# A change to a kernel

A Trainium2 kernel in raw Bass. Each change is traced through the code before it is run; then its result is given, and at the end why.

## The inputs

From the reference program:

~~~python
D_MODEL = 1024
BATCH = 1
SEQ = 2048
DEPTH = 2
CHUNK = 64
D_MIX = D_MODEL
HEAD_DIM = 64
ATT_WIDTH = D_MIX // 2
ATT_HEADS = ATT_WIDTH // HEAD_DIM
ATT_KV_HEADS = ATT_HEADS // 4
ATT_GROUP = ATT_HEADS // ATT_KV_HEADS
KV_WIDTH = ATT_KV_HEADS * HEAD_DIM
WINDOW = 128
WINDOW_CHUNKS = WINDOW // CHUNK
POOL_WIDTH = D_MIX // 4
POOL_WINDOWS = (2, 4, 8, 16)
POOL_GROUPS = len(POOL_WINDOWS)
POOL_GROUP_DIM = POOL_WIDTH // POOL_GROUPS
RET_WIDTH = D_MIX // 4
RET_HEADS = RET_WIDTH // HEAD_DIM
ROPE_BASE = 10000.0
IN_SIZES = (ATT_WIDTH, KV_WIDTH, KV_WIDTH, POOL_WIDTH, RET_WIDTH, RET_WIDTH, RET_WIDTH, RET_WIDTH)
D_IN = sum(IN_SIZES)
IN_SPLITS = [int(s) for s in np.cumsum(IN_SIZES)[:-1]]
N_EXPERTS = 32
N_EXPERT_GROUPS = 8
EXPERTS_PER_GROUP = N_EXPERTS // N_EXPERT_GROUPS
TOP_K = 2
D_EXPERT = D_MODEL // 2
EPS = 1e-6
kernel_name = "hybrid_swa_pool_retention_grouped_moe"
_drawn_inputs = setup_inputs
def setup_inputs(seed: int = 0) -> dict:
    key = jax.random.key(seed)
    ks = jax.random.split(key, 16)
    f32 = jnp.float32
    n = lambda k, shape, sc: jax.random.normal(k, shape, f32) * sc
    return {
        "x": n(ks[0], (BATCH, SEQ, D_MODEL), 1.0),
        "norm_mix": 1.0 + n(ks[1], (DEPTH, D_MODEL), 0.1),
        "w_in": n(ks[2], (DEPTH, D_MODEL, D_IN), D_MODEL ** -0.5),
        "q_norm": 1.0 + n(ks[3], (DEPTH, HEAD_DIM), 0.1),
        "k_norm": 1.0 + n(ks[4], (DEPTH, HEAD_DIM), 0.1),
        "sinks": n(ks[5], (DEPTH, ATT_HEADS), 0.5),
        "pool_w": n(ks[6], (DEPTH, POOL_GROUPS, POOL_GROUP_DIM, POOL_GROUP_DIM), POOL_GROUP_DIM ** -0.5),
        "pool_scale": 1.0 + n(ks[7], (DEPTH, POOL_WIDTH), 0.1),
        "w_out": n(ks[8], (DEPTH, D_MIX, D_MODEL), 0.5 * D_MIX ** -0.5),
        "norm_ffn": 1.0 + n(ks[9], (DEPTH, D_MODEL), 0.1),
        "router_w": n(ks[10], (D_MODEL, N_EXPERTS), D_MODEL ** -0.5),
        "router_b": n(ks[11], (N_EXPERTS,), 0.01),
        "w_gate": n(ks[12], (DEPTH, N_EXPERTS, D_MODEL, D_EXPERT), D_MODEL ** -0.5),
        "w_up": n(ks[13], (DEPTH, N_EXPERTS, D_MODEL, D_EXPERT), D_MODEL ** -0.5),
        "w_down": n(ks[14], (DEPTH, N_EXPERTS, D_EXPERT, D_MODEL), 0.5 * D_EXPERT ** -0.5),
    }
def setup_inputs(seed=0):
    import zlib
    import numpy as np
    out = dict(_drawn_inputs(seed))
    spreads = {}
    factors = {'sinks': 6.636}
    for name, (base, spread) in spreads.items():
        noise = np.random.default_rng([zlib.crc32(name.encode()), seed]).standard_normal(out[name].shape)
        drawn = base * np.exp(spread * noise) if base else spread * noise
        out[name] = __import__('jax').numpy.asarray(drawn.astype(out[name].dtype))
    for name, factor in factors.items():
        out[name] = (out[name] * factor).astype(out[name].dtype)
    return out
~~~

## The kernel

This version passes the check below. Parts that the changes do not touch are left out, as marked.

~~~python
from contextlib import ExitStack
import numpy as np
import concourse.bass as bass
from concourse import mybir
P = 128
SEQ, D, DEPTH = 2048, 1024, 2
TILES = SEQ // P
DC = D // P
DIN = 2048
HD = 64
QW, KVW, UW, RW = 512, 128, 256, 256
Q0, K0, V0 = 0, QW, QW + KVW
# ... lines 13 to 15 left out
NE, DE = 32, 512
FC = DE // P
NT = 168
NT1 = NT - P
WIDTHS = (112, 128, 144, NT)
ROUNDS = -(-SEQ // NT)
STRIDE = ROUNDS * NT
# ... lines 23 to 33 stand in the diff
CONSTS = {}
_at = 0
for _name, _n in (("ident", P), ("before", P), ("ones", P), ("causal", P), ("pool_cur", 4 * P),
                  ("pool_first", 4 * P), ("pool_prev", 4 * P), ("gamma", 128), ("rev8", 8),
                  ("rev32", 32), ("slot0", 32), ("thr", ROUNDS), ("token", 1)):
# ... lines 39 to 41 left out
def constant_arrays():
    c = np.zeros((P, NCONST), np.float64)
    def put(name, a):
        at, n = CONSTS[name]
        c[:, at:at + n] = np.asarray(a, np.float64).reshape(P, n)
# ... lines 47 to 51 left out
    cur, first, prev = (np.zeros((P, 4, P)) for _ in range(3))
    for n, w in enumerate(WINDOWS):
        band = (j - i >= 0) & (j - i < w)
        cur[:, n] = band / w - (i == j)
# ... lines 56 to 72 left out
    at = (np.arange(SEQ) % P + 1)[:, None]
    scale = np.concatenate([gamma[None] ** at, gamma[None] ** -at * HD ** -0.5], 1)
# ... lines 75 to 79 left out
def small_parameters(norm_mix, norm_ffn, q_norm, k_norm, sinks, pool_w, pool_scale, router_w, router_b):
# ... lines 81 to 85 left out
    router = np.broadcast_to(router_w.reshape(DC, P, NE).transpose(1, 0, 2).reshape(1, P, DC * NE), (DEPTH, P, DC * NE))
    bias = np.broadcast_to(router_b.reshape(1, 1, NE), (DEPTH, P, NE))
# ... lines 88 to 90 left out
def program(nc, x, small, w_in, w_out, w_gate, w_up, w_down, consts_d, rot_d, pads_d, out):
    hrows = nc.dram_tensor("hrows", (SEQ + PADS, D), F32).ap()
    table = nc.dram_tensor("table", (NE * STRIDE, 2), I32).ap()
    with ExitStack() as ctx:
        def sb(name, cols, dt=F32):
            return ctx.enter_context(nc.sbuf_tensor(name, [P, cols], dt))
        def sem(name):
            return ctx.enter_context(nc.semaphore(name))
        bank = [ctx.enter_context(nc.psum_tensor(f"bank{i}", [P, 512], F32)) for i in range(8)]
        bA, bB, bC, bD, bE, bF, bIP0, bIP1 = bank
        bIP = [bIP0, bIP1]
        cst = sb("cst", NCONST)
        def const(name, p0=0, p1=P):
            at, n = CONSTS[name]
            return cst[p0:p1, at:at + n]
        ident, before, ones, causal = (const(n) for n in ("ident", "before", "ones", "causal"))
# ... lines 107 to 116 stand in the diff
        pw = par[:, 26:154].rearrange("p (j e) -> p j e", j=2)
        pscale = par[:, 154:156]
        rw = par[:, 156:412].rearrange("p (d e) -> p d e", d=DC)
        rb = par[:, 412:444]
        qgs = sb("qgs", 1)
        base = sb("base", 32)
        count = sb("count", 4)
        rounds = sb("rounds", 1, I32)
        tab0 = sb("tab0", 64, I32)
        tab1 = sb("tab1", 64, I32)
        counts = sb("counts", 32, I32)
        cur = [sb(f"cur{b}", 4, I32) for b in range(2)]
        rows_in = [sb(f"rows_in{b}", 2, I32) for b in range(2)]
# ... lines 130 to 186 stand in the diff
        proj_psum, proj_ready = sem("proj_psum"), sem("proj_ready")
        qk_ready, rope_ready, pe_qkrT = sem("qk_ready"), sem("rope_ready"), sem("pe_qkrT")
        qkT_ready, rT_ready, pe_scores = sem("qkT_ready"), sem("rT_ready"), sem("pe_scores")
        neg_max, exp_done, probs_ready = sem("neg_max"), sem("exp_done"), sem("probs_ready")
        inner_ready, pe_h2T, h2T_ready, pe_router = sem("inner_ready"), sem("pe_h2T"), sem("h2T_ready"), sem("pe_router")
        pe_ykv, kvd_read, ysq_ready, z_ready = sem("pe_ykv"), sem("kvd_read"), sem("ysq_ready"), sem("z_ready")
        exp_gate, silu_ready, yc_ready = sem("exp_gate"), sem("silu_ready"), sem("yc_ready")
        pe_pT, pT_ready, pe_lin, pool_ready = sem("pe_pT"), sem("pT_ready"), sem("pe_lin"), sem("pool_ready")
        pe_ycT, ycT_ready, pe_pv, attn_ready = sem("pe_ycT"), sem("ycT_ready"), sem("pe_pv"), sem("attn_ready")
        vw_ready = sem("vw_ready")
        pe_oproj, x_new = sem("pe_oproj"), sem("x_new")
        sumsq_2, h2n_ready = sem("sumsq_2"), sem("h2n_ready")
        exp_router, picks_ready, pe_rank = sem("exp_router"), sem("picks_ready"), sem("pe_rank")
        rank_read = sem("rank_read")
        slots_ready = sem("slots_ready")
        passed = sem("passed")
# ... lines 203 to 208 stand in the diff
        x_adds = sem("x_adds")
        targets_ready = sem("targets_ready")
        block = ctx.enter_context(nc.Block())
        def gu_at(f, k, w):
            n = 2 * f + k
            return (bC, bD, bE)[n // 3][:, (n % 3) * NT:(n % 3) * NT + w]
        def wait_alone(e, s, value):
            e.wait_ge(s, value)
            e.sem_inc(passed, 1)
# ... lines 218 to 227 left out
        def has_next(s):
            return not isinstance(s, int) or s < TILES - 1
# ... lines 230 to 235 left out
        def half_count(l, s, b):
            if isinstance(s, int):
# ... lines 238 to 242 left out
        def rows(t):
            return bass.ds(t * P, P)
        @block.sync
        def _(e):
# ... lines 247 to 249 left out
            with e.Fori(0, DEPTH) as l:
                h0 = e.snap(halves)
                def load_x(dst, full, t):
                    with e.If(l == 0):
                        e.dma_start(dst, x[rows(t), :]).then_inc(full, 16)
                    with e.Else():
                        e.dma_start(dst, out[rows(t), :]).then_inc(full, 16)
                def load_par():
                    e.dma_start(par[:, :], small[bass.ds(l, 1)].rearrange("o p n -> p (o n)")).then_inc(par_full, 16)
# ... lines 259 to 265 stand in the diff
                wait_alone(e, down_done, h0 * 2 + 2)
                with e.If(l == 0):
                    wait_alone(e, x_adds, 1)
                    for k in range(PADS // P):
                        e.dma_start(hrows[SEQ + k * P:SEQ + (k + 1) * P, :], h2n).then_inc(pad_rows, 16)
                        e.dma_start(out[SEQ + k * P:SEQ + (k + 1) * P, :], h2n).then_inc(pad_rows, 16)
                with e.Else():
                    load_par()
                    wait_alone(e, x_adds, h0 * 2 + 1)
                    e.dma_start(xf[0], out[rows(0), :]).then_inc(xf_full[0], 16)
                e.dma_start(win[:, 3], w_in[bass.ds(l, 1), :, 1536:2048].rearrange(
                    "o (d p) c -> p (o d) c", p=P)).then_inc(win_full[3], 16)
                def rest():
                    e.dma_start(wout[:, :, :], w_out[bass.ds(l, 1)].rearrange(
                        "o (d p) c -> p (o d) c", p=P)).then_inc(wout_full, 16)
                    e.dma_start(table.rearrange("(p n) k -> p (n k)", p=P),
                                pads_d.rearrange("(p n) k -> p (n k)", p=P)).then_inc(table_clear, 16)
                def step(s, b, front, back, tail):
                    t0 = l * TILES + s
                    if tail:
                        wait_alone(e, h2n_ready, t0 - 1)
# ... lines 287 to 293 stand in the diff
                        e.dma_start(rt[b].rearrange("p n h d -> p (n h d)"), rot_d[rows(s), :]).then_inc(rt_full[b], 16)
                        if back:
                            wait_alone(e, hn_ready, t0)
                        if has_next(s):
                            load_x(xf[1 - b], xf_full[1 - b], s + 1)
                        if tail:
                            wait_alone(e, x_stored, (t0 - 1) * 16)
                        load_x(xr[b], xr_full[b], s)
                    if front and not back:
                        rest()
# ... lines 304 to 321 stand in the diff
                with e.Fori(0, R) as r:
                    h = e.snap(halves)
                    wait_alone(e, x_adds, h * 2 + 1)
                    def expert(i, half, b):
                        n = h * 2 + i
                        slot = i * STRIDE + r * NT
                        wait_alone(e, gu_done, n * 2 + 2)
                        e.dma_start(tab0[:, :].rearrange("p (e k) -> p e k", k=2)[:, bass.ds(i, 1)].rearrange("p o k -> p (o k)"),
                                    table[bass.ds(slot, P), :]).then_inc(tab_full[b], 16)
                        e.dma_start(tab1[0:NT1, :].rearrange("p (e k) -> p e k", k=2)[:, bass.ds(i, 1)].rearrange("p o k -> p (o k)"),
# ... lines 332 to 341 stand in the diff
            e.wait_ge(x_stored, DEPTH * TILES * 16)
            e.wait_ge(h_stored, DEPTH * TILES * 16)
            e.wait_ge(table_clear, DEPTH * 16)
            e.wait_ge(pad_rows, PADS // P * 32)
        @block.gpsimd
# ... lines 347 to 354 stand in the diff
            e.reg_mov(halves, 0)
            with e.Fori(0, DEPTH) as l:
                wait_alone(e, table_clear, (l + 1) * 16)
                def step(s, b, front, back, tail):
                    t0 = l * TILES + s
                    o = 1 - b
                    if back:
                        wait_alone(e, silu_ready, t0)
                        wait_alone(e, z_ready, t0)
                        e.tensor_tensor(yc.rearrange("p (j a e) -> p a j e", j=2, a=2), z,
                                        sg.rearrange("p (j a e) -> p a j e", j=2, a=2), ALU.mult).then_inc(yc_ready, 1)
                    if tail:
                        wait_alone(e, slots_ready, t0 - 1)
                        for k in range(2):
                            e.indirect_dma_start(
                                table, bass.IndirectOffsetOnAxis(ap=sloti[b][:, k:k + 1].bitcast(U32), axis=0),
                                pay[b][:, 2 * k:2 * k + 2], None).then_inc(slots_written, 16)
                    if front:
                        wait_alone(e, proj_ready, t0 * 4 + 3)
                        wait_alone(e, rt_full[b], half_count(l, s, b))
                        src = proj[b][:, RQ0:RQ0 + 512].rearrange("p (h k d) -> p h k d", h=8, k=2)
                        dst = rk.rearrange("p (h k d) -> p h k d", h=8, k=2)
# ... lines 377 to 387 left out
                        e.tensor_copy(upv[b][96:128, :], proj[b][96:128, U0:U0 + UW]).then_inc(rope_ready, 1)
# ... lines 389 to 393 left out
                        e.tensor_copy(v0w[o][64:128, :], proj[b][64:128, V0:V0 + KVW]).then_inc(vw_ready, 1)
                        e.drain()
                    if tail:
                        wait_alone(e, slots_written, (t0 - 1) * 32)
                        e.nop().then_inc(slots_free, 1)
# ... lines 399 to 403 left out
                with e.Fori(0, R):
# ... lines 405 to 407 left out
                    def gather(i, half, b):
                        wait_alone(e, tab_full[b], (h + half + 1) * 32)
# ... lines 410 to 414 left out
                        e.indirect_dma_start(xg[0:NT1, 1, :], None, hrows, bass.IndirectOffsetOnAxis(
                            ap=rows_in[b][0:NT1, 1:2].bitcast(U32), axis=0)).then_inc(gathered, 16)
# ... lines 417 to 419 left out
                    def add(n, b, following=None):
                        wait_alone(e, y_read, n * 4 + 1)
# ... lines 422 to 430 left out
                        e.drain().then_inc(x_adds, 1)
# ... lines 432 to 448 left out
        def _(e):
# ... lines 450 to 454 left out
            with e.Fori(0, DEPTH) as l:
                e.wait_ge(par_full, (l + 1) * 16)
                def sumsq_front(s, b):
                    e.wait_ge(xf_full[b], half_count(l, s, b))
                    a(squares, xf[b], ACT.Square, accum_out=stat[:, 0:1]).then_inc(sumsq_f, 1)
                sumsq_front(0, 0)
                def step(s, b, front, back, tail):
                    t0 = l * TILES + s
                    o = 1 - b
                    if back:
# ... lines 465 to 468 left out
                        a(kTr[:, :, o, :], bD[:, 0:256].rearrange("p (g n) -> p g n", g=2), ACT.Copy,
                          scale=kg).then_inc(qkT_ready, 1)
                        e.wait_ge(proj_ready, t0 * 4)
                        a(eg, proj[o][:, RG0:RG0 + RW], ACT.Exp, scale=-1.0).then_inc(exp_gate, 1)
                    if front:
# ... lines 474 to 477 left out
                        a(proj[b][:, 0:512], bIP0[:, :], ACT.Copy).then_inc(proj_ready, 1)
                    if back:
                        e.wait_ge(neg_max, t0)
                        for k in range(2):
                            for g in range(4):
                                n = 4 * k + g
                                a(pr[:, k, g], (bC, bD)[k][:, g * P:(g + 1) * P], ACT.Exp, bias=stat[:, 16 + n:17 + n],
                                  scale=1.0, accum_out=stat[:, 24 + n:25 + n])
                        a(stat[:, 40:48], stat[:, 32:40], ACT.Exp).then_inc(exp_done, 1)
                    if front:
                        e.wait_ge(proj_psum, t0 * 4 + 2)
                        a(proj[b][:, 512:1024], bIP1[:, :], ACT.Copy).then_inc(proj_ready, 1)
                    if tail:
                        e.wait_ge(pe_router, t0 - 1)
                        a(es, bA[:, 0:32], ACT.Exp, scale=-1.0).then_inc(exp_router, 1)
# ... lines 493 to 497 left out
                    if front:
                        e.wait_ge(proj_psum, t0 * 4 + 3)
                        a(proj[b][:, 1024:1536], bIP0[:, :], ACT.Copy).then_inc(proj_ready, 1)
                    if back:
                        e.wait_ge(pe_pT, t0)
                        for k in range(2):
                            a(prT[:, k].rearrange("p g n -> p (g n)"), (bC, bD)[k][:, :], ACT.Copy)
                        e.drain().then_inc(pT_ready, 1)
                        e.wait_ge(pe_lin, t0)
                        for j in range(2):
                            a(mixT[:, 4 + j], bB[:, j * P:(j + 1) * P], ACT.Copy, scale=pscale[:, j:j + 1])
                        e.drain().then_inc(pool_ready, 1)
                    if front:
                        e.wait_ge(proj_psum, t0 * 4 + 4)
                        a(proj[b][:, 1536:2048], bIP1[:, :], ACT.Copy).then_inc(proj_ready, 1)
                    if back:
                        e.wait_ge(pe_pv, t0)
                        a(mixT[:, 0:4].rearrange("p j n -> p (j n)"), bF[:, :], ACT.Copy).then_inc(attn_ready, 1)
                        e.wait_ge(x_new, t0 * 2)
                        a(squares, xr[o], ACT.Square, accum_out=stat[:, 4:5]).then_inc(sumsq_2, 1)
                steps(e, step)
# ... lines 519 to 549 stand in the diff
        def _(e):
            v = nc.vector
            e.nop().then_inc(rank_read, 1)
            e.nop().then_inc(slots_free, 2)
# ... lines 554 to 559 stand in the diff
                w = dst.shape[1]
                val, y, t = newton[:, 0:w], newton[:, 16:16 + w], newton[:, 32:32 + w]
                v.tensor_scalar(val, src, 1.0 / n, EPS, ALU.mult, ALU.add)
                e.drain()
                v.tensor_scalar(t.bitcast(I32), val.bitcast(I32), 1, None, ALU.logical_shift_right)
                e.drain()
                v.tensor_scalar(y.bitcast(I32), t.bitcast(I32), -1.0, float(0x5f3759df), ALU.mult, ALU.add)
                e.drain()
                for k in range(3):
                    v.tensor_tensor(t, y, y, ALU.mult)
                    e.drain()
                    v.scalar_tensor_tensor(out=t, in0=t, scalar=-0.5, in1=val, op0=ALU.mult, op1=ALU.mult)
                    e.drain()
                    v.scalar_tensor_tensor(out=dst if k == 2 else y, in0=t, scalar=1.5, in1=y, op0=ALU.add, op1=ALU.mult)
                    e.drain()
            def bc(ap, shape):
                return ap.to_broadcast(shape)
            def norm_front(l, s):
                e.wait_ge(sumsq_f, l * TILES + s + 1)
                rstd(stat[:, 1:2], stat[:, 0:1], D)
            e.wait_ge(consts_full, 16)
            with e.Fori(0, DEPTH) as l:
# ... lines 582 to 586 left out
                def hn_of(s, b):
                    norm_front(l, s)
                    v.tensor_scalar(hn, xf[b], stat[:, 1:2], None, ALU.mult).then_inc(hn_ready, 1)
# ... lines 590 to 595 left out
                e.wait_ge(x_adds, e.snap(halves) * 2 + 1)
                hn_of(0, 0)
                def step(s, b, front, back, tail):
# ... lines 599 to 602 left out
                    if back:
                        e.wait_ge(pe_qkrT, t0)
                        v.tensor_copy(rT.rearrange("p j n -> p (j n)"), bE[:, :]).then_inc(rT_ready, 1)
# ... lines 606 to 631 left out
                    if back:
# ... lines 633 to 637 left out
                        v.tensor_tensor(sg, eg, proj[o][:, RG0:RG0 + RW], ALU.mult).then_inc(silu_ready, 1)
# ... lines 639 to 643 left out
                        v.tensor_tensor(pr.rearrange("p a g n -> p (a g) n"), pr.rearrange("p a g n -> p (a g) n"),
                                        bc(stat[:, 24:32].unsqueeze(2), [P, 8, P]), ALU.mult).then_inc(probs_ready, 1)
# ... lines 646 to 660 left out
                    if back:
                        e.wait_ge(pe_ycT, t0)
                        v.tensor_copy(mixT[:, 6:8].rearrange("p j n -> p (j n)"), bE[:, 0:256]).then_inc(ycT_ready, 1)
# ... lines 664 to 683 left out
                    if back:
                        for k in range(2):
# ... lines 686 to 689 left out
                            v.tensor_tensor(xr[o][:, cols], xr[o][:, cols], bIP[k][:, :], ALU.add).then_inc(x_new, 1)
# ... lines 691 to 698 left out
                        v.tensor_scalar(h2n, xr[o], stat[:, 5:6], None, ALU.mult).then_inc(h2n_ready, 1)
# ... lines 700 to 708 left out
                def route(l, s, b):
# ... lines 710 to 738 left out
                    v.tensor_tensor(pick, oh1, oh2, ALU.add).then_inc(picks_ready, 1)
# ... lines 740 to 747 left out
                def place(l, s, b):
# ... lines 749 to 759 left out
                    v.tensor_tensor_reduce(junk, oh1, slots, 1.0, 0.0, ALU.mult, ALU.add, slotf[:, 0:1])
                    e.drain()
                    v.tensor_tensor_reduce(junk, oh2, slots, 1.0, 0.0, ALU.mult, ALU.add, slotf[:, 1:2])
                    e.drain().then_inc(rank_read, 1)
                    v.tensor_copy(sloti[b][:, :], slotf).then_inc(slots_ready, 1)
                v.tensor_copy(tok[:, :], bc(const("token"), [P, 2]))
                e.drain()
                steps(e, step)
                v.tensor_tensor(base[:, :], base[:, :], const("slot0"), ALU.subtract)
# ... lines 769 to 772 left out
                v.tensor_scalar(junk[:, 0:ROUNDS], const("thr"), count[:, 0:1], None, ALU.is_lt)
                e.drain()
                v.tensor_reduce(count[:, 1:2], junk[:, 0:ROUNDS], X, ALU.add)
                e.drain()
                v.tensor_copy(rounds[:, :], count[:, 1:2]).then_inc(rounds_ready, 1)
                R = read_rounds(e, l)
                with e.Fori(0, R):
                    h = e.snap(halves)
# ... lines 781 to 800 stand in the diff
        def _(e):
            halves = e.alloc_register("pe_halves")
            e.reg_mov(halves, 0)
            mm = nc.tensor.matmul
            def tr(dst, src, m=P):
                return nc.tensor.transpose(dst, src, ident[0:m, 0:m])
            e.wait_ge(consts_full, 16)
            with e.Fori(0, DEPTH) as l:
                e.wait_ge(y_read, e.snap(halves) * 8 + 1)
                e.wait_ge(par_full, (l + 1) * 16)
                def step(s, b, front, back, tail):
                    t0 = l * TILES + s
                    o = 1 - b
                    first = isinstance(s, int) and s == 1
                    def chunk(n, part=(0, DC)):
# ... lines 816 to 853 left out
                    if back:
                        e.wait_ge(qkT_ready, t0)
                        for g in range(2):
                            for c in range(2):
                                for a in range(2):
                                    ph = slice(64 * a, 64 * a + 64)
                                    q = qT[ph, g, c].rearrange("p j n -> p (j n)")
                                    at = (2 * g + c) * P
                                    dst = (bC, bD)[a]
# ... lines 863 to 886 left out
                    if back:
# ... lines 888 to 893 left out
                        for g in range(4):
                            ph = slice(64 * (g % 2), 64 * (g % 2) + 64)
                            dst = bB[ph, 256 + P * (g // 2):256 + P * (g // 2) + P]
# ... lines 897 to 905 left out
                        for a in range(2):
                            for j in range(2):
                                ph = slice(64 * a, 64 * a + 64)
                                dst = (bE, bF)[a][:, 64 * j:64 * j + 64]
# ... lines 910 to 930 left out
                    if back:
                        e.wait_ge(pT_ready, t0)
                        e.wait_ge(vw_ready, t0)
                        for a in range(2):
                            ph = slice(64 * a, 64 * a + 64)
                            for g in range(2):
                                for c in range(2):
                                    val = (v0w[o] if c == 0 else proj[o][:, V0:V0 + KVW])[:, 64 * g:64 * g + 64]
                                    dst = bF[ph, :].rearrange("p (j n) -> p j n", j=4)[:, 2 * g:2 * g + 2, 64 * c:64 * c + 64]
                                    i = mm(dst, val, prT[:, a, 2 * g + c], start=True, stop=True)
                        i.then_inc(pe_pv, 1)
                    if tail:
                        e.wait_ge(picks_ready, t0 - 1)
                        mm(bA[:, 32:64], before, pick, start=True, stop=True)
                        mm(bA[:, 64:96], ones, pick, start=True, stop=True).then_inc(pe_rank, 1)
# ... lines 946 to 970 left out
                with e.Fori(0, R) as r:
                    h = e.snap(halves)
                    seen = e.snap(r * NT)
                    def x_in(n, first, ks=range(4)):
                        if ks[0] == 0:
                            e.wait_ge(gathered, (n + 1) * 32)
                        for k in ks:
                            if k < 2 and not first:
                                e.wait_ge(y_read, (n - 1) * 4 + k)
                            if k >= 2:
                                e.wait_ge(xT_read, n * 4 + k - 1)
                            for j in range(2):
                                d = 2 * k + j
                                at = (bA, bB)[k % 2][:, j * NT:j * NT + NT]
                                tr(at[:, 0:P], xg[:, 0, d * P:(d + 1) * P])
                                i = tr(at[:, P:NT], xg[0:NT1, 1, d * P:(d + 1) * P], NT1)
                            i.then_inc(pe_xT, 1)
                    def y_out(n, ks=range(4)):
                        if ks[0] == 0:
                            e.wait_ge(yT_ready, n)
                        for k in ks:
                            if k >= 2:
                                wait_alone(e, y_read, (n - 1) * 4 + k)
                            m0, m = (0, P) if k < 2 else (P, NT1)
                            for j in range(4):
# ... lines 996 to 1032 stand in the diff
                    def expert(i, half, b):
# ... lines 1034 to 1049 stand in the diff
                    experts(e, expert)
                    y_out(h * 2 + NE)
                    e.reg_add(halves, halves, NE // 2)
_SMALL = ["norm_mix", "norm_ffn", "q_norm", "k_norm", "sinks", "pool_w", "pool_scale", "router_w", "router_b"]
def kernel(**inputs):
# ... lines 1055 to 1058 left out
    arrays = {"x": inputs["x"].reshape(SEQ, D), "small": small_parameters(*(inputs[n] for n in _SMALL))}
    arrays.update((name, inputs[name]) for name in ("w_in", "w_out", "w_gate", "w_up", "w_down"))
# ... lines 1061 to 1064 left out
    out = nc.dram_tensor("out", (SEQ + PADS, D), F32, kind="ExternalOutput").ap()
    program(nc, *args, out)
    r = run_bass_kernel_spmd(nc, [arrays], core_ids=[0]).results[0]["out"]
    return r[:SEQ].reshape(1, SEQ, D)
~~~

## The check

Each version is built for the chip and then run in the instruction-level simulator with its race detector on. The run must end, and the outputs must be finite and agree with the reference within bounds. A version can fail by a data race, a semaphore race, a deadlock, NaN or inf, wrong values, a read of memory that it has not written, or a refusal by the build. The simulator fills memory that was never written with NaN and refuses most reads of bytes that still belong to an earlier tile. The race detector takes semaphore waits and drains, with what follows from them, as order. Queue order serves between TensorE's matmuls and transposes, except in the row-tile case below; on another engine it does not order a compute instruction's write after an earlier compute instruction's read, whatever the distance. It also counts as data races, when nothing orders them, two engines on one PSUM bank and 32-partition quadrant, reads included; two matmuls from different row tiles of one tiling mode into one bank and quadrant; and two Pool instructions in which different Q7 cores both read or both write the same 16 partitions, the cores being counted from each operand's start partition. A wait on an engine's compute instruction covers its earlier compute instructions. Most reads of SBUF or PSUM bytes last written under another tensor's name are refused, padding included.

## Change 1, to the kernel above

~~~diff
--- before.py
+++ after.py
@@ -23,11 +23,12 @@
 PADS = 256
 EPS = 1e-6
 BIG = 1e30
-ARENA = 25024
+ARENA = 23744
 WINDOWS = (2, 4, 8, 16)
 F32 = mybir.dt.float32
 I32 = mybir.dt.int32
 U32 = mybir.dt.uint32
+F32R = mybir.dt.float32r
 ALU = mybir.AluOpType
 ACT = mybir.ActivationFunctionType
 X = mybir.AxisListType.X
@@ -107,10 +108,6 @@
         pool_cur = const("pool_cur").rearrange("p (g n) -> p g n", g=4)
         pool_first = const("pool_first").rearrange("p (g n) -> p g n", g=4)
         pool_prev = const("pool_prev").rearrange("p (g n) -> p g n", g=4)
-        wts = sb("wts", 24576)
-        win = wts[:, 0:16384].rearrange("p (n d c) -> p n d c", n=4, d=DC)
-        wout = wts[:, 16384:24576].rearrange("p (d c) -> p d c", d=DC)
-        wexp = wts[:, :].rearrange("p (b g n) -> p b g n", b=2, g=3)
         par = sb("par", 2 * DC + 2 + 8 + 128 + 2 + 256 + 32)
         gmix, gffn = par[:, 0:8], par[:, 8:16]
         qg, kg, sink = par[:, 16:17], par[:, 17:18], par[:, 18:26]
@@ -130,57 +127,67 @@
         stat = sb("stat", 64)
         newton = sb("newton", 48)
         tok = sb("tok", 2)
-        arena = sb("arena", ARENA)
-        used = {"mix": 0, "moe": 0}
-        def part(phase, n):
-            at = used[phase]
-            used[phase] = at + n
-            assert used[phase] <= ARENA, used
-            return arena[:, at:at + n]
-        xf = [part("mix", D) for _ in range(2)]
-        xr = [part("mix", D) for _ in range(2)]
-        hn, hT = part("mix", D), part("mix", D).rearrange("p (d n) -> p d n", d=DC)
-        proj = [part("mix", DIN) for _ in range(2)]
-        h2n, h2T = part("mix", D), part("mix", D).rearrange("p (d n) -> p d n", d=DC)
-        sq, qn, kn = part("mix", 640), part("mix", 512), part("mix", 256)
-        rk = part("mix", 512)
-        rtmp = part("mix", 1024).rearrange("p (n h d) -> p n h d", n=4, h=8)
-        rt = [part("mix", 512).rearrange("p (n h d) -> p n h d", n=2, h=8) for _ in range(2)]
-        qT = part("mix", 512).rearrange("p (g c j n) -> p g c j n", g=2, c=2, j=2)
-        kTr = part("mix", 512).rearrange("p (g r n) -> p g r n", g=2, r=2)
-        rT = part("mix", 512).rearrange("p (j n) -> p j n", j=4)
-        pr = part("mix", 1024).rearrange("p (a g n) -> p a g n", a=2, g=4)
-        prT = part("mix", 1024).rearrange("p (a g n) -> p a g n", a=2, g=4)
-        v0w = [part("mix", 128) for _ in range(2)]
-        upv = [part("mix", 256) for _ in range(2)]
-        iT = part("mix", 512).rearrange("p (h n) -> p h n", h=4)
-        dT = part("mix", 256).rearrange("p (j n) -> p j n", j=2)
-        state = [part("mix", 128).rearrange("p (j e) -> p j e", j=2) for _ in range(2)]
-        kv = part("mix", 128).rearrange("p (j e) -> p j e", j=2)
-        ysq, z = (part("mix", 256).rearrange("p (a j e) -> p a j e", a=2, j=2) for _ in range(2))
-        yc = part("mix", 256)
-        squares = part("mix", 512).bitcast(mybir.dt.bfloat16)
-        eg, sg = part("mix", 256), part("mix", 256)
-        mixT = part("mix", D).rearrange("p (d n) -> p d n", d=DC)
-        es, sc, bi, mb, mb2 = (part("mix", 32) for _ in range(5))
-        r32, oh1, oh2, pick, slots, junk = (part("mix", 32) for _ in range(6))
-        g2, g2n = part("mix", 16).rearrange("p (g k) -> p g k", g=8), part("mix", 16).rearrange("p (g k) -> p g k", g=8)
-        g8 = [part("mix", 8) for _ in range(6)]
-        slotf = part("mix", 2)
         sloti = [sb(f"sloti{b}", 2, I32) for b in range(2)]
         pay = [sb(f"pay{b}", 4, I32) for b in range(2)]
-        xg = part("moe", 2 * D).rearrange("p (k d) -> p k d", k=2)
-        xT = part("moe", DC * NT).rearrange("p (d n) -> p d n", d=DC)
-        sgm = part("moe", FC * NT).rearrange("p (f n) -> p f n", f=FC)
-        hTm = part("moe", FC * NT).rearrange("p (f n) -> p f n", f=FC)
-        yTs = part("moe", DC * NT).rearrange("p (d n) -> p d n", d=DC)
-        ysb = part("moe", 2 * D).rearrange("p (k d) -> p k d", k=2)
+        kTr = sb("kTr", 512).rearrange("p (g r n) -> p g r n", g=2, r=2)
+        v0w = [sb(f"v0w{b}", 128) for b in range(2)]
+        upv = [sb(f"upv{b}", 256) for b in range(2)]
+        mix_memory = ExitStack()
+        wts = mix_memory.enter_context(nc.sbuf_tensor("wts", [P, 24576], F32))
+        win = wts[:, 0:16384].rearrange("p (n d c) -> p n d c", n=4, d=DC)
+        wout = wts[:, 16384:24576].rearrange("p (d c) -> p d c", d=DC)
+        arena = mix_memory.enter_context(nc.sbuf_tensor("arena", [P, ARENA], F32))
+        used = [0]
+        def part(n):
+            at = used[0]
+            used[0] = at + n
+            assert used[0] <= ARENA, used
+            return arena[:, at:at + n]
+        xf = [part(D) for _ in range(2)]
+        xr = [part(D) for _ in range(2)]
+        h2n = part(D)
+        hn, hT = part(D), part(D).rearrange("p (d n) -> p d n", d=DC)
+        proj = [part(DIN) for _ in range(2)]
+        h2T = part(D).rearrange("p (d n) -> p d n", d=DC)
+        sq, qn, kn = part(640), part(512), part(256)
+        rk = part(512)
+        rtmp = part(1024).rearrange("p (n h d) -> p n h d", n=4, h=8)
+        rt = [part(512).rearrange("p (n h d) -> p n h d", n=2, h=8) for _ in range(2)]
+        qT = part(512).rearrange("p (g c j n) -> p g c j n", g=2, c=2, j=2)
+        rT = part(512).rearrange("p (j n) -> p j n", j=4)
+        pr = part(1024).rearrange("p (a g n) -> p a g n", a=2, g=4)
+        prT = part(1024).rearrange("p (a g n) -> p a g n", a=2, g=4)
+        iT = part(512).rearrange("p (h n) -> p h n", h=4)
+        dT = part(256).rearrange("p (j n) -> p j n", j=2)
+        state = [part(128).rearrange("p (j e) -> p j e", j=2) for _ in range(2)]
+        kv = part(128).rearrange("p (j e) -> p j e", j=2)
+        ysq, z = (part(256).rearrange("p (a j e) -> p a j e", a=2, j=2) for _ in range(2))
+        yc = part(256)
+        squares = part(512).bitcast(mybir.dt.bfloat16)
+        eg, sg = part(256), part(256)
+        mixT = part(D).rearrange("p (d n) -> p d n", d=DC)
+        es, sc, bi, mb, mb2 = (part(32) for _ in range(5))
+        r32, oh1, oh2, pick, slots, junk = (part(32) for _ in range(6))
+        g2, g2n = part(16).rearrange("p (g k) -> p g k", g=8), part(16).rearrange("p (g k) -> p g k", g=8)
+        g8 = [part(8) for _ in range(6)]
+        slotf = part(2)
+        mix_memory.close()
+        w_raw = sb("w_raw", 12 * 1024).rearrange("p (u n) -> p u n", u=12)
+        w_hi = sb("w_hi", 12 * 1024, F32R).rearrange("p (u n) -> p u n", u=12)
+        xg = sb("xg", 2 * D).rearrange("p (k d) -> p k d", k=2)
+        ysb = sb("ysb", 2 * D).rearrange("p (k d) -> p k d", k=2)
+        yTs = sb("yTs", DC * NT).rearrange("p (d n) -> p d n", d=DC)
+        sgm = sb("sgm", FC * NT).rearrange("p (f n) -> p f n", f=FC)
+        hid = sb("hid", FC * NT).rearrange("p (f n) -> p f n", f=FC)
+        x_hi, x_lo = (sb(f"x_{n}", DC * NT, F32R).rearrange("p (d n) -> p d n", d=DC) for n in ("hi", "lo"))
+        hid_hi, hid_lo = (sb(f"hid_{n}", FC * NT, F32R).rearrange("p (f n) -> p f n", f=FC) for n in ("hi", "lo"))
+        w_lo = sb("w_lo", 12 * 1024, F32R).rearrange("p (u n) -> p u n", u=12)
         consts_full, pad_rows = sem("consts_full"), sem("pad_rows")
         par_full, wout_full = sem("par_full"), sem("wout_full")
         win_full = [sem(f"win_full{n}") for n in range(4)]
         xf_full, xr_full, rt_full = ([sem(f"{n}_full{b}") for b in range(2)] for n in ("xf", "xr", "rt"))
         x_stored, h_stored, table_clear = sem("x_stored"), sem("h_stored"), sem("table_clear")
-        w_full = [[sem(f"w_full{g}{b}") for b in range(2)] for g in range(3)]
+        w_full = [sem(f"w_full{g}") for g in range(3)]
         tab_full = [sem(f"tab_full{b}") for b in range(2)]
         slots_written, gathered, added = sem("slots_written"), sem("gathered"), sem("added")
         sumsq_f, hn_ready, pe_hnT, hT_ready = sem("sumsq_f"), sem("hn_ready"), sem("pe_hnT"), sem("hT_ready")
@@ -203,6 +210,8 @@
         slots_free = sem("slots_free")
         rounds_ready = sem("rounds_ready")
         gu_done, down_done = sem("gu_done"), sem("down_done")
+        hi_ready, lo_ready = sem("hi_ready"), sem("lo_ready")
+        first_half = sem("first_half")
         pe_xT, xT_read = sem("pe_xT"), sem("xT_read")
         pe_y, y_read = sem("pe_y"), sem("y_read")
         silu_done, hid_ready, yT_ready = sem("silu_done"), sem("hid_ready"), sem("yT_ready")
@@ -259,7 +268,7 @@
                 with e.If(l == 0):
                     e.dma_start(xf[0], x[rows(0), :]).then_inc(xf_full[0], 16)
                     load_par()
-                wait_alone(e, down_done, h0 * 2 + 1)
+                wait_alone(e, lo_ready, h0 * 24 + 9)
                 for n in range(3):
                     e.dma_start(win[:, n], w_in[bass.ds(l, 1), :, n * 512:(n + 1) * 512].rearrange(
                         "o (d p) c -> p (o d) c", p=P)).then_inc(win_full[n], 16)
@@ -287,7 +296,7 @@
                         e.dma_start(hrows[rows(s - 2), :], h2n).then_inc(h_stored, 16)
                     if isinstance(s, int) and s == TILES:
                         wait_alone(e, proj_psum, (l + 1) * TILES * 4)
-                        load_weights(0, 0)
+                        load_weights(0)
                     if front:
                         if tail:
                             wait_alone(e, rope_ready, t0 - 1)
@@ -304,18 +313,19 @@
                     if back:
                         wait_alone(e, x_new, t0 * 2)
                         e.dma_start(out[rows(s - 1), :], xr[1 - b]).then_inc(x_stored, 16)
-                def load_weights(i, b, n=None):
-                    for g in range(2):
-                        for k, w in enumerate((w_gate, w_up)):
-                            src = w[bass.ds(l, 1), bass.ds(i, 1), g * 512:(g + 1) * 512, :]
-                            e.dma_start(wexp[:, b, g, k * 2048:(k + 1) * 2048].rearrange("p (d f) -> p d f", d=4),
-                                        src.rearrange("o u (d p) f -> p (o u d) f", p=P)).then_inc(w_full[g][b], 16)
-                    if n is not None:
-                        wait_alone(e, down_done, n + 1)
-                    for k in range(2):
-                        src = w_down[bass.ds(l, 1), bass.ds(i, 1), k * 256:(k + 1) * 256, :]
-                        e.dma_start(wexp[:, b, 2, k * 2048:(k + 1) * 2048].rearrange("p (f c) -> p f c", f=2),
-                                    src.rearrange("o u (f p) c -> p (o u f) c", p=P)).then_inc(w_full[2][b], 16)
+                def load_weights(i, n=None):
+                    for g in range(3):
+                        if n is not None:
+                            wait_alone(e, lo_ready, n * 12 + 4 * g + 1)
+                        for k in range(2):
+                            if g < 2:
+                                src = (w_gate, w_up)[k][bass.ds(l, 1), bass.ds(i, 1), g * 512:(g + 1) * 512, :]
+                                dst = w_raw[:, 4 * g:4 * g + 4, 512 * k:512 * k + 512]
+                                e.dma_start(dst, src.rearrange("o u (d p) f -> p (o u d) f", p=P)).then_inc(w_full[g], 16)
+                            else:
+                                src = w_down[bass.ds(l, 1), bass.ds(i, 1), k * 256:(k + 1) * 256, :]
+                                e.dma_start(w_raw[:, 8 + 2 * k:10 + 2 * k],
+                                            src.rearrange("o u (f p) c -> p (o u f) c", p=P)).then_inc(w_full[g], 16)
                 steps(e, step)
                 R = read_rounds(e, l)
                 wait_alone(e, slots_written, (l + 1) * TILES * 32)
@@ -332,10 +342,9 @@
                                     table[bass.ds(slot + P, NT1), :]).then_inc(tab_full[b], 16)
                         if isinstance(i, int) and i == 0:
                             with e.If(r > 0):
-                                wait_alone(e, down_done, n + 1)
-                                load_weights(i, b)
+                                load_weights(i, n)
                         else:
-                            load_weights(i, b, n)
+                            load_weights(i, n)
                     experts(e, expert)
                     e.reg_add(halves, halves, NE // 2)
             wait_alone(e, x_adds, e.snap(halves) * 2 + 1)
@@ -347,8 +356,8 @@
         def _(e):
             e.memset(h2n, 0.0)
             for k in range(2):
-                e.memset(v0w[k], 0.0)
-                e.memset(upv[k], 0.0)
+                e.memset(v0w[k][:, :], 0.0)
+                e.memset(upv[k][:, :], 0.0)
             e.memset(kTr, 0.0)
             e.drain().then_inc(x_adds, 1)
             halves = e.alloc_register("pool_halves")
@@ -519,31 +528,51 @@
                 R = read_rounds(e, l)
                 with e.Fori(0, R):
                     h = e.snap(halves)
-                    def y_out(n, b):
-                        e.wait_ge(x_adds, n)
-                        for k in range(4):
-                            e.wait_ge(pe_y, (n - 1) * 4 + k + 1)
-                            m = P if k < 2 else NT1
-                            a(ysb[0:m, k // 2, (k % 2) * 512:(k % 2) * 512 + 512], (bA, bB)[k % 2][0:m, :],
-                              ACT.Copy, scale=cur[b][0:m, 1 + 2 * (k // 2):2 + 2 * (k // 2)].bitcast(F32)).then_inc(y_read, 1)
+                    def y_out(n, b, k):
+                        if k == 0:
+                            e.wait_ge(x_adds, n)
+                        e.wait_ge(pe_y, (n - 1) * 4 + k + 1)
+                        m = P if k < 2 else NT1
+                        a(ysb[0:m, k // 2, (k % 2) * 512:(k % 2) * 512 + 512], (bA, bB)[k % 2][0:m, :],
+                          ACT.Copy, scale=cur[b][0:m, 1 + 2 * (k // 2):2 + 2 * (k // 2)].bitcast(F32)).then_inc(y_read, 1)
+                    def high(n, u0, u1):
+                        for u in range(u0, u1):
+                            if u % 4 == 0:
+                                e.wait_ge(w_full[u // 4], (n + 1) * 32)
+                            a(w_hi[:, u], w_raw[:, u], ACT.Copy).then_inc(hi_ready, 1)
+                    high(h * 2, 0, 8)
                     def expert(i, half, b):
                         n = h * 2 + i
-                        if isinstance(i, int) and i == 0:
+                        first, last = (isinstance(i, int) and i == k for k in (0, NE - 1))
+                        if first:
                             e.wait_ge(targets_ready, e.snap(turns) + 1)
+                            high(n, 8, 12)
                         else:
-                            y_out(n, 1 - b)
+                            high(n, 8, 10)
+                            y_out(n, 1 - b, 0)
+                            y_out(n, 1 - b, 1)
+                            high(n, 10, 11)
+                            y_out(n, 1 - b, 2)
+                            high(n, 11, 12)
+                            y_out(n, 1 - b, 3)
+                        if not last:
+                            e.wait_ge(first_half, n + 1)
+                            high(n + 1, 0, 4)
                         e.wait_ge(gu_done, n * 2 + 5)
                         a(sgm[:, 0:2], bC[:, 0:3 * NT].rearrange("p (k n) -> p k n", n=NT)[:, 0::2], ACT.Silu).then_inc(silu_done, 1)
                         a(sgm[:, 2], gu_at(2, 0, NT), ACT.Silu).then_inc(silu_done, 1)
                         e.wait_ge(gu_done, n * 2 + 6)
                         a(sgm[:, 3], gu_at(3, 0, NT), ACT.Silu).then_inc(silu_done, 1)
+                        if not last:
+                            high(n + 1, 4, 8)
                         e.wait_ge(down_done, n + 3)
                         for k, bk in enumerate((bF, bIP0, bIP1)):
                             m = 3 if k < 2 else 2
                             a(yTs[:, 3 * k:3 * k + m].rearrange("p d n -> p (d n)"), bk[:, 0:m * NT], ACT.Copy)
                         e.drain().then_inc(yT_ready, 1)
                     experts(e, expert)
-                    y_out(h * 2 + NE, 1)
+                    for k in range(4):
+                        y_out(h * 2 + NE, 1, k)
                     e.reg_add(halves, halves, NE // 2)
                     e.reg_add(turns, turns, 1)
         @block.vector
@@ -554,6 +583,7 @@
             e.nop().then_inc(gu_done, 4)
             e.nop().then_inc(down_done, 2)
             e.nop().then_inc(y_read, 1)
+            e.nop().then_inc(lo_ready, 9)
             halves = e.alloc_register("dve_halves")
             e.reg_mov(halves, 0)
             def rstd(dst, src, n):
@@ -781,20 +811,41 @@
                     def x_in(n):
                         for k in range(4):
                             e.wait_ge(pe_xT, n * 4 + k + 1)
-                            v.tensor_tensor(xT[:, 2 * k:2 * k + 2], (bA, bB)[k % 2][:, 0:2 * NT].rearrange("p (d n) -> p d n", d=2),
-                                            bc(gffn[:, 2 * k:2 * k + 2].unsqueeze(2), [P, 2, NT]), ALU.mult).then_inc(xT_read, 1)
+                            bk = (bA, bB)[k % 2]
+                            v.tensor_tensor(x_hi[:, 2 * k:2 * k + 2], bk[:, 0:2 * NT].rearrange("p (d n) -> p d n", d=2),
+                                            bc(gffn[:, 2 * k:2 * k + 2].unsqueeze(2), [P, 2, NT]), ALU.mult)
+                            e.drain()
+                            for j in range(2):
+                                d = 2 * k + j
+                                v.scalar_tensor_tensor(out=x_lo[:, d], in0=bk[:, j * NT:j * NT + NT], scalar=gffn[:, d:d + 1],
+                                                       in1=x_hi[:, d], op0=ALU.mult, op1=ALU.subtract)
+                            e.drain().then_inc(xT_read, 1)
+                    def low(n, u0, u1):
+                        for u in range(u0, u1):
+                            e.wait_ge(hi_ready, n * 12 + u + 1)
+                            v.tensor_tensor(w_lo[:, u], w_raw[:, u], w_hi[:, u], ALU.subtract).then_inc(lo_ready, 1)
+                    def hidden(f0, f1, up):
+                        v.tensor_tensor(hid[:, f0:f1], sgm[:, f0:f1], up, ALU.mult)
+                        v.tensor_tensor(hid_hi[:, f0:f1], sgm[:, f0:f1], up, ALU.mult)
+                        e.drain()
+                        v.tensor_tensor(hid_lo[:, f0:f1], hid[:, f0:f1], hid_hi[:, f0:f1], ALU.subtract).then_inc(hid_ready, 1)
                     x_in(h * 2)
+                    low(h * 2, 0, 8)
                     def expert(i, half, b):
                         n = h * 2 + i
+                        last = isinstance(i, int) and i == NE - 1
+                        low(n, 8, 12)
+                        if not last:
+                            low(n + 1, 0, 4)
                         e.wait_ge(silu_done, n * 3 + 1)
-                        v.tensor_tensor(hTm[:, 0], sgm[:, 0], gu_at(0, 1, NT), ALU.mult).then_inc(hid_ready, 1)
+                        hidden(0, 1, gu_at(0, 1, NT).unsqueeze(1))
                         e.wait_ge(silu_done, n * 3 + 2)
-                        v.tensor_tensor(hTm[:, 1:3], sgm[:, 1:3], bD[:, 0:3 * NT].rearrange("p (k n) -> p k n", n=NT)[:, 0::2],
-                                        ALU.mult).then_inc(hid_ready, 1)
+                        hidden(1, 3, bD[:, 0:3 * NT].rearrange("p (k n) -> p k n", n=NT)[:, 0::2])
                         e.wait_ge(silu_done, n * 3 + 3)
-                        v.tensor_tensor(hTm[:, 3], sgm[:, 3], gu_at(3, 1, NT), ALU.mult).then_inc(hid_ready, 1)
-                        if not (isinstance(i, int) and i == NE - 1):
+                        hidden(3, 4, gu_at(3, 1, NT).unsqueeze(1))
+                        if not last:
                             x_in(n + 1)
+                            low(n + 1, 4, 8)
                     experts(e, expert)
                     e.reg_add(halves, halves, NE // 2)
         @block.tensor
@@ -996,37 +1047,43 @@
                                 d = 4 * (k % 2) + j
                                 i = tr((bA, bB)[k % 2][0:m, j * P:(j + 1) * P], yTs[:, d, m0:m0 + m])
                             i.then_inc(pe_y, 1)
-                    def hidden(b, f, k, d, w):
-                        lhs = wexp[:, b, d // 4, k * 2048 + d % 4 * 512 + f * P:k * 2048 + d % 4 * 512 + f * P + P]
+                    def mm3(dst, lhs, rhs_hi, rhs_lo, start, stop):
+                        mm(dst, w_hi[lhs], rhs_hi, start=start, stop=False, skip_group_check=True)
+                        mm(dst, w_hi[lhs], rhs_lo, start=False, stop=False, skip_group_check=True)
+                        return mm(dst, w_lo[lhs], rhs_hi, start=False, stop=stop, skip_group_check=True)
+                    def hidden(f, k, d, w):
+                        lhs = (slice(None), d, slice(k * 512 + f * P, k * 512 + f * P + P))
                         start = d == 0 and k == 0 and f != 1
-                        return mm(gu_at(f, k, w), lhs, xT[:, d, 0:w], start=start, stop=(d == DC - 1), skip_group_check=True)
+                        return mm3(gu_at(f, k, w), lhs, x_hi[:, d, 0:w], x_lo[:, d, 0:w], start, d == DC - 1)
                     e.wait_ge(y_read, h * 8 + 1)
                     x_in(h * 2, True)
-                    def products(i, n, half, b, w):
+                    def products(i, n, w):
                         first, last = (isinstance(i, int) and i == k for k in (0, NE - 1))
                         for d in range(4):
                             for k in range(2):
                                 for f in range(FC):
-                                    hidden(b, f, k, d, w)
+                                    j = hidden(f, k, d, w)
+                            if d == 3:
+                                j.then_inc(first_half, 1)
                             if not first and d >= 1:
                                 y_out(n, ((0, 1), (2,), (3,))[d - 1])
-                        wait_alone(e, w_full[1][b], (h + half + 1) * 32)
+                        wait_alone(e, lo_ready, n * 12 + 17)
                         for f in range(FC):
                             for k in range(2):
                                 for d in range(4, DC):
-                                    j = hidden(b, f, k, d, w)
+                                    j = hidden(f, k, d, w)
                             if f >= 2:
                                 j.then_inc(gu_done, 1)
                         if not last:
                             x_in(n + 1, isinstance(i, int), (0, 1))
-                        wait_alone(e, w_full[2][b], (h + half + 1) * 32)
+                        wait_alone(e, lo_ready, n * 12 + 21)
                         for f in range(FC):
                             if f != 2:
                                 wait_alone(e, hid_ready, n * 3 + (1, 2, 2, 3)[f])
                             for d in range(DC):
-                                lhs = wexp[:, b, 2, f * D + d * P:f * D + d * P + P]
+                                lhs = (slice(None), 8 + f, slice(d * P, d * P + P))
                                 dst = (bF, bIP0, bIP1)[d // 3][:, (d % 3) * NT:(d % 3) * NT + w]
-                                j = mm(dst, lhs, hTm[:, f, 0:w], start=(f == 0 and d % 3 == 0), stop=(f == FC - 1), skip_group_check=True)
+                                j = mm3(dst, lhs, hid_hi[:, f, 0:w], hid_lo[:, f, 0:w], f == 0 and d % 3 == 0, f == FC - 1)
                             if f < 2 and not last:
                                 x_in(n + 1, False, (f + 2,))
                         j.then_inc(down_done, 1)
@@ -1034,16 +1091,16 @@
                         n = h * 2 + i
                         def at_width(k):
                             if k == len(WIDTHS) - 1:
-                                products(i, n, half, b, NT)
+                                products(i, n, NT)
                                 return
                             with e.If(tokens <= seen + WIDTHS[k]):
-                                products(i, n, half, b, WIDTHS[k])
+                                products(i, n, WIDTHS[k])
                             with e.Else():
                                 at_width(k + 1)
                         e.wait_ge(xT_read, n * 4 + 4)
-                        wait_alone(e, w_full[0][b], (h + half + 1) * 32)
+                        wait_alone(e, lo_ready, n * 12 + 13)
                         if isinstance(i, int) and i == 0:
-                            products(i, n, half, b, NT)
+                            products(i, n, NT)
                         else:
                             tokens = e.value_load(counts[0:1, bass.ds(i, 1)], min_val=0, max_val=SEQ)
                             at_width(0)
~~~

### Trace

1. The hunks, in order.
- `ARENA` shrinks to 23744; `F32R` is added.
- `wts` and `wexp` leave the persistent space.
- `kTr`, `v0w`, `upv` become tensors of their own. `wts` and `arena` live in `mix_memory`, which closes. Then `w_raw`, `w_hi`, `xg`, `ysb`, `yTs`, `sgm`, `hid`, `x_hi/lo`, `hid_hi/lo`, `w_lo` take the same space. `w_full` drops to three semaphores.
- New semaphores `hi_ready`, `lo_ready`, `first_half`.
- Sync: the `win` loads wait on `lo_ready`; `load_weights` fills the single buffer `w_raw`.
- Pool: memsets get `[:, :]`.
- Scalar: `high` copies `w_raw` to `w_hi`; `y_out` runs per k.
- Vector: `lo_ready` is seeded with 9; new `x_in`, `low`, `hidden`.
- Tensor: `mm3` on float32r operands; waits move from `w_full` to `lo_ready`.

2. Space, in fp32 columns. Expert phase: 36864 for three weight buffers, 4096 for `xg` and `ysb`, 1344 `yTs`, 672 `sgm`, 672 `hid`, 2688, 1344: total 47680. Mix phase: 24576 + 23744 = 48320. With the 1280 moved out this is 49600, equal to the old 24576 + 25024. The peak does not grow.

3. Overlap map, assuming the freed space is refilled from the same base in order (allocator not printed). `w_raw` 0..12288 covers `win[:, 0..2]`. `w_hi` covers `win[:, 3]` (its units 0..3) and `wout` (units 4..11). In arena offsets: `xg` = `xf`; `ysb` = `xr`; `yTs` 4096..5440 covers `h2n`; `x_hi` starts at 6784, over `hT` and `proj[0]`; `w_lo` 10816..23104 covers `h2T`, `rk`, `rt`, `pr`, `prT`, `state`, `mixT` and part of `proj[1]`.

4. Counts of `lo_ready`. After unit u of expert n the value is 9 + 12n + u + 1. Tensor waits `n * 12 + 13`, `+ 17`, `+ 21` mean units 3, 7, 11 of expert n. The sync wait `n * 12 + 4 * g + 1` for g = 0 equals 9 + 12(n−1) + 4: unit 3 of expert n−1; g = 1 gives unit 7, g = 2 unit 11. `low` waits `hi_ready, n * 12 + u + 1`, so both readers of `w_raw` have finished. The order of increments on both engines is 0..7, 8..11, next 0..3, next 4..7, twelve per expert. At the layer start `h0 * 24 + 9` is 9 for layer 0 and all lows afterwards. The counts agree.

5. `w_full[g]` gets two DMAs of 16 per expert and is waited at `(n + 1) * 32`. The next pair is issued only after `lo_ready` of this group, which follows that wait. No second pair can fill the count.

6. Does the early `load_weights(0)` at `s == TILES` hit live mix data? It writes `w_raw` only, over `win[:, 0..2]`, behind `wait_alone(e, proj_psum, (l + 1) * TILES * 4)`. That wait closes it. `high(h * 2, 0, 8)` overwrites `wout` after `read_rounds`, which the vector engine signals after its last step. The body of `read_rounds` is left out.

7. Writes of `w_hi`/`w_lo` against TensorE reads. Units 0..3 of n+1: `e.wait_ge(first_half, n + 1)`, attached to the last d = 3 matmul; the Trainium skill, "PSUM — Partial Sum Buffer", states that matmuls complete in program order. Units 4..7 follow `gu_done, n * 2 + 6`, the last gate/up matmul of n given the seed 4. Units 8..11 of n follow the previous expert's `down_done, n + 3`. `low` inherits each order through `hi_ready`. At a new round the leading `high` follows that same wait and `pe_y`.

8. Is there a cycle? Expert 1: scalar runs `high(1, 8, 10)`, needing `w_full[2]` 64, needing `lo_ready` 21, reached in vector expert 0. `y_out(1, ., 0)` needs `pe_y` from tensor expert 1, which needs `lo_ready` 25 and `xT_read` 8. Vector expert 0 supplies both, since `low(1, 0, 4)` needs only `first_half` 1 and `w_full[0]` 64. `low(1, 0, 4)` stands before `hidden`, but tensor's second half needs only 17. `x_in(1)` parts k = 2, 3 are issued inside the down loop after `hid_ready` 1 and 2, already produced. `low(1, 4, 8)` follows and serves tensor's wait at 29. No cycle appears.

9. Neighbours on the vector engine. `x_lo` reads `x_hi` after `e.drain()`; `hid_lo` likewise. Is `hid` rewritten after its earlier read by the `hid_lo` instruction of expert n−1? `x_in` drains lie between; across rounds `x_in(h * 2)` does. `low` has one read set ordered by `hi_ready`. `x_hi` is rewritten after `pe_xT`, which follows gate/up of n in TensorE order.

10. Layer 1 reuse. `win[:, 0..2]` loads follow all lows. `win[:, 3]` over `w_hi` follows `down_done, h0 * 2 + 2`. `xf[0]` follows `x_adds`. `hn_of` waits `x_adds`; tensor waits `y_read`. `h2n` for the pad rows is read only at l = 0.

11. Names. Does a read meet bytes last written under another name? `kTr` and `v0w` depend on the one-time memset; they and `upv` are now outside the overlap. `state` stays in the arena under `w_lo`; its reset per layer lies in omitted lines. For narrow widths, `sgm` reads full `NT` columns of PSUM; expert 0 runs at `NT` and fills them. `yTs`, `hid*`, `x_*` are written whole before use. `xg[0:NT1, 1]` and `ysb[0:m]` are written and read on 40 partitions. `proj[o]` values are written each step. No printed read is foreign.

12. Operands. Matmul pairs are both float32r. `w_hi` comes from an activation, the others from vector instructions, none from DMA; the Trainium skill, "DMA: Bandwidth & Descriptors", says a float32r DMA destination casts, and the loads target fp32 `w_raw`. `low` mixes fp32 and float32r inputs; `x_lo` takes one PSUM input and an SBUF scalar, within the one-input rule. All widths are even, 128 output partitions. On builder checks for float32r operands of matmuls and vector instructions the Trainium skill does not say.

13. PSUM flags. In `mm3` only the first matmul carries `start`. Slots n = 2f + k: starts at n = 0 (bC), 4 (bD), 6 (bE). At d = 0, k = 0: f = 1 overwrites slot 2 on cleared bits; k = 1 slots 1, 3, 5, 7 overwrite after their bank's start. The second and third matmul accumulate. Down starts at d = 0, 3, 6 for f = 0. The dropped lo×lo term is second order.

14. Weighing. No printed line yields a certain fault. The riskiest new access is `high(h * 2, 0, 8)` and the following `low` writing over `wout` and the arena at the phase change, ordered through `read_rounds`; next is `high(n + 1, 0, 4)`, closed by `e.wait_ge(first_half, n + 1)`. Residual risks, ranked: a build refusal over float32r operands, a foreign-name read of arena bytes in layer 1, a race at the phase change. The forecast is a pass.

Verdict before the run: it passes the check (chance of passing: 62 in 100).

### Result

The version passed the check.

## Why change 1 passed

A near version read memory that it had not written, or went out of bounds:

~~~text
RuntimeError: Attempt to read data for sbuf tensor arena (id: 27) accessed memory that's potentially conflicting with
  - w_lo (line 97, 
~~~

From that version to this one:

~~~diff
--- before.py
+++ after.py
@@ -24,5 +24,5 @@
 EPS = 1e-6
 BIG = 1e30
-ARENA = 25024
+ARENA = 23744
 WINDOWS = (2, 4, 8, 16)
 F32 = mybir.dt.float32
@@ -130,4 +130,7 @@
         sloti = [sb(f"sloti{b}", 2, I32) for b in range(2)]
         pay = [sb(f"pay{b}", 4, I32) for b in range(2)]
+        kTr = sb("kTr", 512).rearrange("p (g r n) -> p g r n", g=2, r=2)
+        v0w = [sb(f"v0w{b}", 128) for b in range(2)]
+        upv = [sb(f"upv{b}", 256) for b in range(2)]
         mix_memory = ExitStack()
         wts = mix_memory.enter_context(nc.sbuf_tensor("wts", [P, 24576], F32))
@@ -152,10 +155,7 @@
         rt = [part(512).rearrange("p (n h d) -> p n h d", n=2, h=8) for _ in range(2)]
         qT = part(512).rearrange("p (g c j n) -> p g c j n", g=2, c=2, j=2)
-        kTr = part(512).rearrange("p (g r n) -> p g r n", g=2, r=2)
         rT = part(512).rearrange("p (j n) -> p j n", j=4)
         pr = part(1024).rearrange("p (a g n) -> p a g n", a=2, g=4)
         prT = part(1024).rearrange("p (a g n) -> p a g n", a=2, g=4)
-        v0w = [part(128) for _ in range(2)]
-        upv = [part(256) for _ in range(2)]
         iT = part(512).rearrange("p (h n) -> p h n", h=4)
         dT = part(256).rearrange("p (j n) -> p j n", j=2)
@@ -357,6 +357,6 @@
             e.memset(h2n, 0.0)
             for k in range(2):
-                e.memset(v0w[k], 0.0)
-                e.memset(upv[k], 0.0)
+                e.memset(v0w[k][:, :], 0.0)
+                e.memset(upv[k][:, :], 0.0)
             e.memset(kTr, 0.0)
             e.drain().then_inc(x_adds, 1)
~~~

The weak place is data that must outlive a layer. `kTr`, `v0w` and `upv` are zeroed once, by the Pool memsets before `e.Fori(0, DEPTH)`. Each printed write covers only a part: `upv[b][96:128, :]`, `v0w[o][64:128, :]`, `kTr[:, :, o, :]`. After `mix_memory.close()` the expert tensors reuse the space.

The deciding rule comes from the message and the check's wording: most reads of bytes last written under another tensor's name are refused.

In the near version the three were `part(...)` of `arena`. If the freed space refills in order, `w_lo` spans arena columns 10816..23104, `kTr` lay at 16768..17280, and `v0w` and `upv` at 19840..20608. `low` overwrote them in layer 0, and layer 1 read bytes of `kTr` and `v0w` left by it as `arena`. The message names `arena` and `w_lo`; which of the two was read first is not named; the refused bytes were ones that layer 1 had not yet rewritten.

The lines `kTr = sb("kTr", 512)`, `v0w = [sb(...)]` and `upv = [sb(...)]`, placed before `mix_memory = ExitStack()`, keep them out of the reused space. In the kernel before the change, the `"moe"` parts ended at column 8128, below all three, and bore the name `arena`.

On a chip the near version would likely read weight residues; not run.

The trace in hindsight. Step 11 decided it: "now outside the overlap". Step 14 ranked that risk second and called another access riskiest.

False: step 3, `w_lo` "covers ... `mixT`": `mixT` spans 22272..23296, so 832 of 1024 columns. Step 8, "needs only `first_half` 1 and `w_full[0]` 64": it also stands behind `targets_ready` and `w_full[2]` 32. Step 11, `ysb[0:m]` "on 40 partitions": m is 128 for k < 2.

Step 3 assumed the allocator's order, which the message supports only in that `arena` and `w_lo` overlap. Step 6 rested on the omitted `read_rounds`, step 11 on the omitted reset of `state`. The pass settles float32r acceptance by the build, `state`, and the phase change in the simulator; behaviour on a chip is not run.

To carry over. When a change frees SBUF so that new tensors reuse it between phases of a loop, list every buffer initialised once outside that loop or written only in part, and check that it lies outside the reused range or is refilled on each trip.
